# A change to a kernel

A Trainium2 kernel in raw Bass. Each change is traced through the code before it is run; then its result is given, and at the end why.

## The inputs

From the reference program:

~~~python
D_MODEL = 1024
BATCH = 1
SEQ = 256
DEPTH = 1
HEAD_DIM = 64
N_HEADS = D_MODEL // HEAD_DIM
N_HEADS_SB = N_HEADS // 2
N_HEADS_DIL = N_HEADS - N_HEADS_SB
D_SB = N_HEADS_SB * HEAD_DIM
D_DIL = N_HEADS_DIL * HEAD_DIM
DIL_PATTERNS = ((128, 1), (512, 4), (2048, 16))
BLOCK = 128
N_BUCKETS = 32
MAX_DISTANCE = 2048
N_EXPERTS = 16
N_GROUPS = 4
EXPERTS_PER_GROUP = N_EXPERTS // N_GROUPS
TOP_K = 2
D_FF_EXPERT = 1024
ALPHA = (2.0 * DEPTH) ** 0.25
BETA = (8.0 * DEPTH) ** -0.25
LN_EPS = 1e-5
NEG_INF = -1e30
CTX_LEN = 256
GRID_W = 64
N_RET_HEADS = 4
RET_QK_DIM = 256
RET_V_DIM = 512
RET_CHUNK = 128
N_MLA_HEADS = 8
MLA_Q_RANK = 384
MLA_KV_RANK = 256
MLA_QK_NOPE = 128
MLA_QK_ROPE = 64
MLA_V_DIM = 128
Q_BLOCK = 128
N_EXPERTS_2 = 32
TOP_K_2 = 4
D_FF_EXPERT_2 = D_MODEL
SWIGLU_LIMIT = 7.0
SWIGLU_ALPHA = 1.702
MOE_BLOCK = 128
ROPE_BASE = 10000.0
EPS = 1e-6
_drawn_inputs = setup_inputs
def setup_inputs(seed=0):
    out = dict(first_inputs(seed))
    for name, value in second_inputs(seed + 1).items():
        if name != "x":
            out[name + "_2"] = value
    return out
def setup_inputs(seed=0):
    import zlib
    import numpy as np
    out = dict(_drawn_inputs(seed))
    spreads = {}
    factors = {'b_router': 5.929,
     'norm1_g_2': 7.927,
     'norm2_g_2': 3.806,
     'ada_b_2': 3.651,
     'mla_q_norm_g_2': 8.0,
     'mla_w_uq_2': 3.077,
     'mla_kv_norm_g_2': 8.0,
     'router_b_2': 6.555,
     'exp_b_gu_2': 22.782,
     'exp_b_down_2': 64.0,
     'final_norm_g_2': 8.149}
    for name, (base, spread) in spreads.items():
        noise = np.random.default_rng([zlib.crc32(name.encode()), seed]).standard_normal(out[name].shape)
        drawn = base * np.exp(spread * noise) if base else spread * noise
        out[name] = __import__('jax').numpy.asarray(drawn.astype(out[name].dtype))
    for name, factor in factors.items():
        out[name] = (out[name] * factor).astype(out[name].dtype)
    return out
~~~

## The kernel

This version passes the check below. Parts that the changes do not touch are left out, as marked.

~~~python
import math
from contextlib import ExitStack
import numpy as np
import concourse.bass as bass
from concourse import mybir
F32 = mybir.dt.float32
I32 = mybir.dt.int32
ALU = mybir.AluOpType
ACT = mybir.ActivationFunctionType
AX_X = mybir.AxisListType.X
P = 128
T = 256
TC = T // P
D = 1024
KC = D // P
# ... lines 16 to 20 left out
CAP = 64
FF = 1024
E1, TOP1, GRP = 16, 2, 4
E2, TOP2 = 32, 4
# ... lines 25 to 31 left out
MH, QR, KVR, NOPE, ROPE, MV = 8, 384, 256, 128, 64, 128
# ... lines 33 to 44 left out
for _name, _rows in (("g_sb", 4), ("g_dil", 4), ("n1g", 8), ("n2g", 8), ("qng", 3), ("kvg", 2), ("c", 8),
                     ("cctx", 8), ("ada_b", 48), ("ln1g", 8), ("ln1b", 8)):
# ... lines 47 to 91 left out
def two_block_kernel(nc, a, consts, bias_rows, out):
    with ExitStack() as ctx:
# ... lines 94 to 96 left out
        def S(name):
            if name not in sems:
                sems[name] = ctx.enter_context(nc.semaphore(name))
            return sems[name]
        def stage(name):
            if name in DVE_STAGES:
                return S("dve_stage"), DVE_STAGES.index(name) + 1
            return S("act_stage"), ACT_STAGES.index(name) + 1
# ... lines 105 to 109 left out
        rw1 = sb("rw1", KC * 32)
        rw2 = sb("rw2", KC * 32)
        rb1 = sb("rb1", E1)
        rb2 = sb("rb2", E2)
# ... lines 114 to 118 left out
        misc = sb("misc", 768)
# ... lines 120 to 124 left out
        junk = sb("junk", 512)
        table = sb("table", NB2 + 1, I32)
        rwsh = misc[:, 0:512].rearrange("p (m c) -> p m c", m=2)
        banks = [ctx.enter_context(nc.psum_tensor(f"bank{i}", [P, 512], F32)) for i in range(8)]
# ... lines 129 to 139 left out
        ident, ones, before, suffix, flip = C("ident"), C("ones"), C("before"), C("suffix"), C("flip")
# ... lines 141 to 156 left out
        xgT = B(3, 512)
# ... lines 158 to 162 left out
        xg_rows = B(5, 512)
# ... lines 164 to 197 left out
        mergedT = B(2).rearrange("p (k t) -> p k t", k=KC)
# ... lines 199 to 201 left out
        nT = B(1).rearrange("p (k t) -> p k t", k=KC)
        x3T = B(3).rearrange("p (k t) -> p k t", k=KC)
        mod_bc = B(5).rearrange("p (w d) -> p w d", w=2)
        h2_rows = B(1).rearrange("p (t d) -> p t d", t=TC)
        bgu_rows = pool[0:E2, 8 * BUF:9 * BUF]
# ... lines 207 to 259 left out
        def moe_units(m, e):
            if m == "m1":
# ... lines 262 to 266 left out
        def moe_slot(m, j):
            return part(m, j, 2, 2048) if m == "m2" and j < 4 else part(m, j, 4, 1024)
        MOE = {"m1": (E1, NB1), "m2": (E2, NB2)}
        PLACE = {"a": (0, 1, 2, 3, 4, 5), "m1": (2, 3, 4, 5, 0, 1), "b": (2, 3, 4, 0, 1), "m2": (5, 1, 2, 3, 4, 0)}
        BEFORE = {"a": {}, "m1": {j: ("a", len(units_a) - 6 + j) for j in range(SLOTS)},
                  "b": {n: ("m1", j) for n, j in enumerate((0, 1, 2, 4, 5))},
                  "m2": {j: ("b", len(units_b) - 6 + j) for j in range(1, SLOTS)}}
        def zero_rows(m):
# ... lines 275 to 280 stand in the diff
            E, NB = MOE[m]
            at = 0
            got = []
            for rows, n in ((P, 2 * E), (P, 2 * E), (P, 2 * E), (E, 1), (E, T), (E, T), (E, NB), (E, NB)):
# ... lines 285 to 288 left out
        def open_tile(pe, name, bank=None, among=8):
            if bank is None:
                bank = turn[0] % among
                turn[0] += 1
            tiles[name] = (bank, uses[bank])
            if uses[bank]:
                pe.wait_ge(S(f"bank_free{bank}"), uses[bank])
            uses[bank] += 1
            return banks[bank]
        def filled(ins, name):
            ins.then_inc(S(f"bank_full{tiles[name][0]}"), 1)
        def tile(eng, name):
            bank, use = tiles[name]
            eng.wait_ge(S(f"bank_full{bank}"), use + 1)
            return banks[bank]
# ... lines 304 to 311 left out
        def freed(ins, name):
            ins.then_inc(S(f"bank_free{tiles[name][0]}"), 1)
        block = ctx.enter_context(nc.Block())
        @block.tensor
        def _(pe):
# ... lines 317 to 321 left out
            def transposes(name, src, pairs, among=8, first=0, at=None):
                for cp in range(first, first + pairs):
                    ps = open_tile(pe, (name, cp), bank=None if at is None else at[cp - first], among=among)
                    for c in range(2):
                        for t in range(TC):
                            i = tp(ps[:, c * T + t * P:c * T + t * P + P],
                                   src[:, t, (2 * cp + c) * P:(2 * cp + c + 1) * P], ident)
                    filled(i, (name, cp))
            def by_columns(name, phase, n, w, src, among=8, last=True):
                landed(phase, n)
                for mp_ in range(2):
                    ps = open_tile(pe, (name, mp_), among=among)
                    for m in range(2):
                        for k in range(KC):
                            i = mm(ps[:, m * T:(m + 1) * T], w[:, k, (2 * mp_ + m) * P:(2 * mp_ + m + 1) * P],
                                   src[:, k, :], start=(k == 0), stop=(k == KC - 1))
# ... lines 338 to 401 left out
            def in_columns(kind, mp_):
# ... lines 403 to 406 left out
                for m in range(2):
                    for k in range(KC):
                        i = mm(ps[:, m * T:(m + 1) * T], w[:, k, (2 * mp_ + m) * P:(2 * mp_ + m + 1) * P], xT[:, k, :],
                               start=(k == 0), stop=(k == KC - 1))
# ... lines 411 to 413 left out
            def in_values(kind):
                by_rows([(kind, t) for t in range(TC)], "a", UA[kind], part("a", UA[kind], KC, 512), [(xT, t) for t in range(TC)],
                        512, among=4)
            def ada_round(q):
                if q == 0:
                    pe.wait_ge(*stage("silc_ready"))
                ps = open_tile(pe, ("ada", q), bank=4)
# ... lines 421 to 436 left out
            def sb_suffix(p):
                pe.wait_ge(S("sb_softplus"), p + 1)
                for j, h in enumerate((2 * p, 2 * p + 1)):
# ... lines 440 to 442 left out
                    mm(ps[:, 128:256], ones, sp[:, 256:384], start=False, stop=False, skip_group_check=True)
                    filled(mm(ps[:, 256:384], suffix, sp[:, 256:384], start=False, stop=True, skip_group_check=True),
                           ("R", h))
            sb_o = [open_tile(pe, ("sb_o", t), bank=6 + t) for t in range(TC)]
            def sb_values(p):
                pe.wait_ge(S("sb_weights"), p + 1)
                for j, h in enumerate((2 * p, 2 * p + 1)):
                    w = sb_work[:, p % 2, 3, j * 384:(j + 1) * 384]
                    c = slice(h * HD, (h + 1) * HD)
# ... lines 452 to 490 left out
            def logits(m, srcT, t, w, gs=(0, 1)):
                E, _ = MOE[m]
                ps = banks[tiles[m, "logits", t][0]]
                for g in gs:
                    for k in range(4 * g, 4 * g + 4):
# ... lines 496 to 508 stand in the diff
                    for f in range(2):
                        Y = open_tile(pe, (m, "Y", t, f), bank=4 + 2 * t + f)
                        zeros = zero_rows(m)[0:CAP, :].bitcast(mybir.dt.bfloat16)
                        mm(Y[:, :], zeros[:, 0:P], zeros[:, 0:512], start=True, stop=False, skip_group_check=True)
# ... lines 513 to 526 left out
            dl_o = [open_tile(pe, ("dl_o", t), bank=(5, 7)[t]) for t in range(TC)]
            def dl_values(h):
                pe.wait_ge(S("dl_pT_ready"), h + 1)
                c = slice(h * HD, (h + 1) * HD)
# ... lines 531 to 556 left out
            for t in range(TC):
                for f in range(2):
                    open_tile(pe, ("wo1", t, f), bank=2 * t + f)
            half_proj("wo1", "a", WOUT0, yT, 0, 0, (0, 1), range(4))
            half_proj("wo1", "a", WOUT0, yT, 1, 0, (0, 1), range(4), last=True)
# ... lines 562 to 567 stand in the diff
            half_proj("wo1", "a", WOUT0, yT, 1, 1, (0,), range(4))
            half_proj("wo1", "a", WOUT0, yT, 1, 1, (1,), range(4), last=True)
            def moe(m, src):
                E, NB = MOE[m]
                sel, gate, posm, nb, selT, gateT, bsel, rnd = route_parts(m)
                XG, G, U, DN = banks[0:4]
# ... lines 574 to 576 left out
                half = [slice(f * CAP, (f + 1) * CAP) for f in range(2)]
                def gather():
                    for t in range(TC):
                        for f in range(2):
                            i = mm(XG[half[f], :], pick[:, t, :], src[:, t, f * 512:(f + 1) * 512], start=(t == 0), stop=(t == TC - 1))
                    i.then_inc(S(f"{m}_rowed"), 1)
                def turn_gathered():
                    for c in range(4):
                        i = tp(XG[:, c * P:(c + 1) * P], xg_rows[:, c * P:(c + 1) * P], ident)
                    i.then_inc(S(f"{m}_gathered"), 1)
                def biases():
                    for w, dst in ((0, G), (1, U)):
                        for f in range(2):
                            at = w * FF + f * 512
                            i = mm(dst[half[f], :], this_expert, bgu_rows[:, at:at + 512], start=True, stop=False)
                    i.then_inc(S(f"{m}_biased"), 1)
                def product(dst, chunks, j):
                    for k in range(4):
                        kk = 4 * (j % 2) + k
                        for f in range(2):
                            i = mm(dst[half[f], :], chunks[kk], weights[j][:, k, f * 512:(f + 1) * 512],
                                   start=(kk == 0), stop=(kk == KC - 1))
                    i.then_inc(S(f"{m}_used"), 1)
                def both_products(chunks, j):
                    for w, dst in ((0, G), (1, U)):
                        for k in range(2):
                            for f in range(2):
                                at = w * FF + f * 512
                                i = mm(dst[half[f], :], chunks[2 * j + k], weights[j][:, k, at:at + 512],
                                       start=False, stop=(j == 3 and k == 1))
                    i.then_inc(S(f"{m}_used"), 1)
                def scatter(last=False):
                    for t in range(TC):
                        for f in range(2):
                            i = mm(Y[t, f][:, :], put[half[f], t * P:(t + 1) * P], y_slot[half[f], :],
# ... lines 612 to 620 left out
                def turn_put():
                    for t in range(TC):
                        i = tp(XG[:, t * P:(t + 1) * P], pick_g[:, t, :, :], ident)
                    i.then_inc(S(f"{m}_put_ps"), 1)
                token_chunks, hid_chunks = ([w[:, c * P + f * CAP:c * P + (f + 1) * CAP] for f in range(2) for c in range(4)]
                                            for w in (xgT, hidT))
                biased = m == "m2"
# ... lines 628 to 633 left out
                ps = open_tile(pe, (m, "pos"), bank=3)
                mm(ps[0:E, 2 * E:2 * E + 1], sel[:, 0:E], ones[:, 0:1], start=True, stop=False)
                mm(ps[0:E, 2 * E:2 * E + 1], sel[:, E:2 * E], ones[:, 0:1], start=False, stop=True)
                mm(ps[:, 0:E], before, sel[:, 0:E], start=True, stop=True)
                mm(ps[:, E:2 * E], ones, sel[:, 0:E], start=True, stop=False)
# ... lines 639 to 646 left out
                ps = open_tile(pe, (m, "start"), bank=1)
                filled(mm(ps[0:E, 0:1], before[0:E, 0:E], nb, start=True, stop=True), (m, "start"))
                ps = open_tile(pe, (m, "turned"), bank=3)
                for t in range(TC):
# ... lines 651 to 657 stand in the diff
                if biased:
# ... lines 659 to 665 stand in the diff
                ps = open_tile(pe, (m, "table"), bank=3)
                mm(ps[0:1, 2 * TC * NB:2 * TC * NB + NB], C("pidx", E), bsel, start=True, stop=True)
                mm(ps[0:1, 2 * TC * NB + NB:2 * TC * NB + NB + 1], nb, ones[0:E, 0:1], start=True, stop=True)
                for t in range(TC):
                    mm(ps[:, t * NB:(t + 1) * NB], selT[:, t * P:(t + 1) * P], bsel, start=True, stop=False)
                    mm(ps[:, t * NB:(t + 1) * NB], ones[0:E, :], rnd, start=False, stop=True)
# ... lines 672 to 679 left out
                with pe.Fori(0, n - 1) as i:
                    pe.wait_ge(S(f"{m}_y_slot"), i + 1)
                    pe.wait_ge(S(f"{m}_put"), i + 1)
                    scatter()
                    pe.wait_ge(S(f"{m}_pick"), i + 2)
# ... lines 685 to 691 stand in the diff
                        biases()
                    pe.wait_ge(S(f"{m}_hidT"), i + 1)
                    for j in (4, 5):
# ... lines 695 to 701 stand in the diff
                        up(j)
                pe.wait_ge(S(f"{m}_y_slot"), n)
                pe.wait_ge(S(f"{m}_put"), n)
                scatter()
# ... lines 706 to 717 left out
            for t in range(TC):
                for g in range(2):
                    pe.wait_ge(S("n1_ready"), 2 * t + g + 1)
                    turn_half("nT", n1_rows, t, g, 2 * t + g)
                if t == 0:
                    start_sums("m1")
                open_tile(pe, ("m1", "logits", t), bank=t)
# ... lines 725 to 731 stand in the diff
                    for g in range(2):
                        ps = open_tile(pe, (name, t, g))
                        for c in range(4):
                            i = tp(ps[:, c * P:(c + 1) * P], srcT[:, 4 * g + c, t * P:(t + 1) * P], ident)
                        filled(i, (name, t, g))
            pe.wait_ge(S("ctxT_ready"), 8)
            for u in range(2):
                n = UB["rk", u]
                by_columns(("kc", u), "b", n, part("b", n, KC, 512), ctxT, last=False)
# ... lines 741 to 744 left out
            for kind in ("rk", "rq"):
                for u in range(2):
                    n = UB[kind, u]
                    by_rows([(kind, u, t) for t in range(TC)], "b", n, part("b", n, KC, 512), [(latT, t) for t in range(TC)],
# ... lines 749 to 757 left out
            def scores(h):
                for jp in range(2):
                    ps = open_tile(pe, ("S", h, jp))
                    for j in range(2):
                        for c in range(2):
                            at = (2 * jp + j) * P
                            i = mm(ps[:, j * T:(j + 1) * T], rkT[:, 2 * h + c, at:at + P], rqT[:, 2 * h + c, :],
# ... lines 765 to 767 left out
            for h in range(RH):
                n = UB["rg", h]
                by_rows([("rg", h, t) for t in range(TC)], "b", n, part("b", n, KC, RV), [(latT, t) for t in range(TC)], RV)
# ... lines 771 to 773 left out
                for g in range(4):
                    ps = open_tile(pe, ("u", h, g))
                    for c in range(2):
                        k = 2 * g + c
                        for j in range(4):
                            i = mm(ps[:, c * T:(c + 1) * T], in_rows[:, j, k * P:(k + 1) * P], dec2[:, j, :], start=(j == 0), stop=(j == 3))
# ... lines 780 to 784 left out
                w = part("b", n, KC, RV)
                pe.wait_ge(S("uT_ready"), 4 * h + 4)
                for t in range(TC):
                    ps = open_tile(pe, ("ro", h, t))
                    for k in range(KC):
                        i = mm(ps[:, :], uT[h % 2][:, k, t * P:(t + 1) * P], w[:, k, :], start=(k == 0), stop=(k == KC - 1))
# ... lines 791 to 793 left out
            for u in range(2):
                n = UB["gr", u]
                by_rows([("gr", u, t) for t in range(TC)], "b", n, part("b", n, KC, 512), [(latT, t) for t in range(TC)], 512)
            n = UB["cq"]
            by_rows([("cq", t) for t in range(TC)], "b", n, part("b", n, KC, QR), [(latT, t) for t in range(TC)], QR)
            n = UB["ck"]
            by_rows([("ck", j) for j in range(4)], "b", n, part("b", n, KC, CKR), both, CKR)
            for u in range(2):
                n = UB["gm", u]
                by_rows([("gm", u, t) for t in range(TC)], "b", n, part("b", n, KC, 512), [(latT, t) for t in range(TC)], 512)
            pe.wait_ge(S("cqn_ready"), 2)
            for name, cs in ((("cqT", 0), (0, 1)), (("cqT", 1), (2,))):
                ps = open_tile(pe, name)
                for c in cs:
                    for t in range(TC):
                        i = tp(ps[:, (c % 2) * T + t * P:(c % 2) * T + (t + 1) * P], cqn[:, t, c * P:(c + 1) * P], ident)
# ... lines 810 to 879 left out
            def mla_logits(p):
# ... lines 881 to 884 left out
                for e in range(2):
                    half = slice(e * ROPE, (e + 1) * ROPE)
# ... lines 887 to 946 left out
            open_tile(pe, ("m2", "logits", 0), bank=2)
# ... lines 948 to 952 left out
            open_tile(pe, ("m2", "logits", 1), bank=3)
# ... lines 954 to 999 left out
        def _(pool_eng):
# ... lines 1001 to 1018 left out
            nc.gpsimd.memset(rw1[:, :], 0.0).then_inc(S("root_set"), 1)
# ... lines 1020 to 1062 left out
        def _(act):
            af = nc.scalar.activation
            chain = [0]
            def link(ins):
                chain[0] += 1
                ins.then_inc(S("act_chain"), 1)
                act.wait_ge(S("act_chain"), chain[0])
            def evac(dst, name, view, sem, scale=1.0, func=ACT.Copy):
# ... lines 1071 to 1089 left out
            af(silc[:, :, 0:2].rearrange("p k v -> p v k"), vecT[:, lo:lo + 2 * KC].rearrange("p (v k) -> p v k", v=2),
               ACT.Silu).then_inc(stage("silc_ready")[0], 1)
            def sb_log(p):
# ... lines 1093 to 1096 left out
                link(af(e, zm, ACT.Abs))
                link(af(e, e, ACT.Exp, scale=-1.0))
                af(e, e, ACT.Ln, bias=1.0).then_inc(S("sb_log"), 1)
            def sb_exp(p):
# ... lines 1101 to 1103 left out
                af(sb_work[:, p % 2, 3, :], sb_work[:, p % 2, 0, :], ACT.Exp).then_inc(S("sb_weights"), 1)
# ... lines 1105 to 1126 left out
            for h in range(HEADS):
# ... lines 1128 to 1135 left out
                af(dl_p[:, h % 2, 0:256], ps[:, 0:256], ACT.Exp, bias=nmx[:, h, 0:1],
                   accum_out=den[:, h, 0:1]).then_inc(S("dl_exp"), 1)
                af(dl_p[:, h % 2, 256:384], ps[:, 256:384], ACT.Exp, bias=nmx[:, h, 1:2],
                   accum_out=den[:, h, 1:2]).then_inc(S("dl_exp"), 1)
                act.wait_ge(S("dl_exp"), 2 * h + 2)
                freed(act.nop(), ("L", h))
            ss = stat[:, 32:36]
            act.wait_ge(S("ld_ctx"), 16)
            for t in range(TC):
                i = af(B(2, 1024, 1024 * t), ctx_rows[:, t, :], ACT.Square, accum_out=ss[:, t:t + 1])
            i.then_inc(stage("ctx_ss")[0], 1)
            act.wait_ge(*stage("mod_ready"))
            for cp in range(4):
                ps = tile(act, ("cT", cp))
                for c in range(2):
                    k = 2 * cp + c
                    i = af(ctxT[:, k, :], ps[:, c * T:(c + 1) * T], ACT.Identity, scale=sc1[:, 2 * k + 1:2 * k + 2],
# ... lines 1153 to 1155 left out
                freed(act.nop(), ("cT", cp))
# ... lines 1157 to 1161 left out
            def moe(m):
                XG, G, _, DN = banks[0:4]
                if m == "m1":
                    lined, natural = (w.rearrange(o, c=4) for w, o in ((xg_rows, "p (c q) -> p q c"), (XG[:, :], "p (q c) -> p q c")))
                else:
                    lined, natural = (w.rearrange(o, j=2, c=2) for w, o in ((xg_rows, "p (j c q) -> p j q c"),
# ... lines 1168 to 1173 stand in the diff
                        act.wait_ge(S(f"{m}_hid"), i + 1)
                        af(act_g, G[:, :], ACT.Silu).then_inc(S(f"{m}_act"), 1)
                    else:
                        act.wait_ge(S(f"{m}_gate"), i + 1)
                        act.wait_ge(S(f"{m}_hid"), i + 1)
                        af(act_g, gate_1, ACT.Sigmoid, scale=SWIGLU).then_inc(S(f"{m}_act"), 1)
                def down_out(i):
                    act.wait_ge(S(f"{m}_used"), SLOTS * i + 12)
# ... lines 1182 to 1188 stand in the diff
                    activated(i)
                    act.wait_ge(S(f"{m}_rowed"), i + 2)
                    rows_out()
                    down_out(i)
# ... lines 1193 to 1195 left out
            e1 = route_parts("m1")[1]
            af(e1, e1, ACT.Exp).then_inc(stage("m1_exp")[0], 1)
            moe("m1")
            act.wait_ge(*stage("x2_ready"))
            for t in range(TC):
                i = af(B(3, 1024, 1024 * t), x_rows[:, t, :], ACT.Square, accum_out=ss[:, 2 + t:3 + t])
            i.then_inc(stage("x2_ss")[0], 1)
            act.wait_ge(S("ld_router"), 16 * 6)
            link(af(lg[:, 8:16], decay[:, :], ACT.Abs))
            link(af(lg[:, 8:16], lg[:, 8:16], ACT.Exp, scale=-1.0))
            af(lg[:, 8:16], lg[:, 8:16], ACT.Ln, bias=1.0).then_inc(stage("decay_log")[0], 1)
            def ret_decay(h):
# ... lines 1208 to 1210 left out
                for j in range(2):
                    u = P * (1 - j)
                    span = slice(u, u + T)
                    lag = C("lag")[:, span]
                    af(dec[:, j, :], lag, ACT.Exp, scale=lg[:, h:h + 1], bias=lg[:, 16 + h:17 + h])
                    af(dec2[:, j, :], lag, ACT.Exp, scale=lg[:, 28 + h:29 + h], bias=lg[:, 20 + h:21 + h])
                    af(dec[:, 2 + j, :], lagf[:, span], ACT.Exp, scale=lg[:, h:h + 1])
                    i = af(dec2[:, 2 + j, :], lagb[:, span], ACT.Exp, scale=lg[:, 4 + h:5 + h])
                i.then_inc(S("ret_decays"), 1)
            for u in range(2):
                for mp_ in range(2):
                    evac(rkT[:, 4 * u + 2 * mp_:4 * u + 2 * mp_ + 2, 0:T], (("kc", u), mp_), two, "rkT_ready", RQK ** -0.5)
# ... lines 1223 to 1228 left out
            for cp in range(4):
                evac(rkT[:, 2 * cp:2 * cp + 2, T:2 * T], ("rkT", cp), two, "rkT_ready", RQK ** -0.5)
# ... lines 1231 to 1234 left out
            for h in range(RH):
# ... lines 1236 to 1243 left out
                for t in range(TC):
                    ps = tile(act, ("ro", h, t))
                    af(junk[:, :], ps[:, :], ACT.Square, accum_out=rss[:, 2 * h + t:2 * h + t + 1]).then_inc(S("ret_ss"), 1)
# ... lines 1247 to 1251 left out
            for t in range(TC):
                ps = tile(act, ("cq", t))
                af(junk[:, 0:QR], ps[:, 0:QR], ACT.Square, accum_out=mss[:, t:t + 1]).then_inc(S("mla_ss"), 1)
                act.wait_ge(S("mla_ss"), t + 1)
            for j in range(4):
                ps = tile(act, ("ck", j))
                af(junk[:, 0:KVR], ps[:, 0:KVR], ACT.Square, accum_out=mss[:, 2 + j:3 + j]).then_inc(S("mla_ss"), 1)
# ... lines 1259 to 1298 left out
            for j in range(8):
                to = (gate_bc, mod_bc)[j // 4]
# ... lines 1301 to 1309 left out
            def gate_exp(t):
                act.wait_ge(*stage(f"m2_shift{t}"))
                to, L = (w[:, t * E2:(t + 1) * E2] for w in (route_parts("m2")[1], rt_logits("m2")))
                af(to, L, ACT.Exp, bias=stat[:, 110 + t:111 + t]).then_inc(stage(f"m2_exp{t}")[0], 1)
# ... lines 1314 to 1324 left out
            for t in range(TC):
                act.wait_ge(*stage(("x4_half", "x4_ready")[t]))
                af(B(3, 1024, 1024 * t), y_rows2[:, t, :], ACT.Square, accum_out=stat[:, 84 + t:85 + t]).then_inc(stage(f"x4_ss{t}")[0], 1)
        @block.vector
        def _(dve):
# ... lines 1330 to 1334 left out
            def link(ins):
                chain[0] += 1
                ins.then_inc(S("dve_chain"), 1)
                dve.wait_ge(S("dve_chain"), chain[0])
# ... lines 1339 to 1343 left out
            def rsqrt(x, scale, eps, meanwhile=None):
                chain_root[0] += 1
                r = root[:, 0:x.shape[1]]
                ts(r, x, scale, eps, ALU.mult, ALU.add).then_inc(S("root_asked"), 1)
# ... lines 1348 to 1378 left out
            def sb_softplus(p):
                dve.wait_ge(S("sb_log"), p + 1)
                w = sb_work[:, p % 2]
                stt(w[:, 2, :], w[:, 0, :], 0.0, w[:, 1, :], ALU.max, ALU.add).then_inc(S("sb_softplus"), 1)
# ... lines 1383 to 1392 left out
            def conditioning(q):
# ... lines 1394 to 1396 left out
                for w in range(2):
                    to = m3[:, 16 * q:16 * (q + 1), w].rearrange("p (g c) -> p g c", g=4)
# ... lines 1399 to 1414 left out
            def dl_max(h):
                ps = tile(dve, ("L", h))
                v.tensor_reduce(nmx[:, h, 0:1], ps[:, 0:256], AX_X, ALU.max, negate=True)
                v.tensor_reduce(nmx[:, h, 1:2], ps[:, 256:384], AX_X, ALU.max, negate=True).then_inc(S("dl_max"), 1)
            def dl_copy(h):
# ... lines 1420 to 1423 left out
                freed(dve.nop(), ("pT", h))
                dve.nop().then_inc(S("dl_pT_ready"), 1)
            for t in range(TC):
                ps = tile(dve, ("sb_o", t))
                link(v.tensor_copy(y_rows[:, t, 0:512], ps[:, :]))
                freed(dve.nop(), ("sb_o", t))
# ... lines 1430 to 1433 left out
            def head_squares(w):
                link(tt(sq[:, :, w], heads[:, :, w], heads[:, :, w], ALU.mult))
                link(v.tensor_reduce(sums[w].rearrange("p (t h) -> p t h", t=TC), sq[:, :, w], AX_X, ALU.add))
# ... lines 1437 to 1443 left out
            def heads_in_columns(*cps):
                for cp in cps:
                    ps = tile(dve, ("yT", cp))
                    for c in range(2):
                        k = 2 * cp + c
                        mark(ts(yT[:, k, :], ps[:, c * T:(c + 1) * T], vecT[:, g0 + k:g0 + k + 1], None, ALU.mult),
                             "yT_ready")
                    freed(dve.nop(), ("yT", cp))
            def ask_root(x, scale, eps):
                chain_root[0] += 1
                ts(root[:, 0:x.shape[1]], x, scale, eps, ALU.mult, ALU.add).then_inc(S("root_asked"), 1)
# ... lines 1455 to 1476 left out
            for t in range(TC):
# ... lines 1478 to 1480 left out
                freed(dve.nop(), ("dl_o", t))
            def meanwhile():
                n2 = VEC["n2g"]
                link(stt(sc2[:, :], m3[:, 32:40, 0], 1.0, vecT[:, n2[0]:n2[1]], ALU.add, ALU.mult))
                dve.wait_ge(S("ld_router"), 16 * 6)
                g1, b1 = (vecT[:, VEC[name][0]:VEC[name][1]] for name in ("ln1g", "ln1b"))
                for i, w, scale, shift in ((0, rw1, g1, b1), (1, rw2, sc2[:, :], m3[:, 24:32, 0])):
                    w3 = w[:, :].rearrange("p (k e) -> p k e", k=KC)
                    link(tt(rwsh[:, i, :].rearrange("p (k e) -> p k e", k=KC), w3, bcast(shift, 32), ALU.mult))
                    link(tt(w3, w3, bcast(scale, 32), ALU.mult))
                mark(dve.nop(), "consts_ready")
# ... lines 1492 to 1496 left out
            dve.wait_ge(*stage("ctx_ss"))
            rsqrt(ss[:, 0:2], 1.0 / D, RMS_EPS)
            for t in range(TC):
# ... lines 1500 to 1505 stand in the diff
            mean_var = stat[:, 88:88 + 2 * TC].rearrange("p (t w) -> p t w", w=2)
            def layer_norm(rows, gb, sem):
                st = stat[:, 96:108]
# ... lines 1509 to 1513 left out
                for t in range(TC):
                    link(stt(rows[:, t, :], rows[:, t, :], mean_var[:, t, 0:1], gb[:, 0, :], ALU.subtract, ALU.mult))
                    link(stt(rows[:, t, :], rows[:, t, :], mean_var[:, t, 1:2], gb[:, 1, :], ALU.mult, ALU.add))
                mark(dve.nop(), sem)
            def layered_rows(t):
                link(tt(x_rows[:, t, :], n1_rows[:, t, :], ln1[:, 0, :], ALU.mult))
                tt(x_rows[:, t, :], x_rows[:, t, :], ln1[:, 1, :], ALU.add).then_inc(S("m1_rows_made"), 1)
            for t in range(TC):
                st = stat[:, 96:108]
                for f in range(2):
                    ps = tile(dve, ("wo1", t, f))
                    xs = x_rows[:, t, f * 512:(f + 1) * 512]
                    link(stt(xs, xs, ALPHA, ps[:, :], ALU.mult, ALU.add))
                    freed(dve.nop(), ("wo1", t, f))
# ... lines 1528 to 1531 left out
                link(v.bn_aggr(mean_var[:, t, :], st))
                rsqrt(mean_var[:, t, 1:2], 1.0, LN_EPS)
                for f in range(2):
# ... lines 1535 to 1544 stand in the diff
            link(tt(tie4, row4.unsqueeze(1).to_broadcast([P, 4, 4]), bcast(row4, 4), ALU.is_lt))
            link(ts(first4, row4, -1.0, 4.0, ALU.mult, ALU.add))
            def choose_groups():
                m, E, G = "m1", E1, E1 // GRP
                sel, gate = route_parts(m)[:2]
                L = rt_logits(m)
# ... lines 1551 to 1556 left out
                for t in range(TC):
                    ps = tile(dve, (m, "logits", t))
                    link(tt(L3[:, t, :], ps[:, 0:E], rb1[:, :], ALU.add))
                    freed(dve.nop(), (m, "logits", t))
                link(v.tensor_reduce(mx, L3, AX_X, ALU.max))
# ... lines 1562 to 1568 left out
                link(tt(gt, gt, eq, ALU.add))
                link(v.tensor_reduce(sg, gt, AX_X, ALU.add))
# ... lines 1571 to 1573 left out
                link(v.tensor_reduce(gs, hg, AX_X, ALU.add))
                link(v.tensor_reduce(mx, gs3, AX_X, ALU.max))
                link(tt(hit3, gs3, bcast(mx, G), ALU.is_equal))
                link(tt(hit3, hit3, first4.unsqueeze(1).to_broadcast([P, TC, G]), ALU.mult))
                link(v.tensor_reduce(mx, hit3, AX_X, ALU.max))
# ... lines 1579 to 1581 left out
                link(v.tensor_reduce(mx, gate3, AX_X, ALU.add))
# ... lines 1583 to 1585 left out
            def choose_one(t):
                E = E2
                L = rt_logits("m2")[:, t * E:(t + 1) * E]
                left = B(9, E, 1152 + t * E)
                top = top8[:, 8 * t:8 * t + 8]
                ps = tile(dve, ("m2", "logits", t))
                link(stt(L, ps[:, 0:E], stat[:, 108 + t:109 + t], rb2[:, :], ALU.mult, ALU.add))
                freed(dve.nop(), ("m2", "logits", t))
# ... lines 1594 to 1597 left out
            def choose_four():
                m, E = "m2", E2
# ... lines 1600 to 1606 left out
                link(v.tensor_reduce(mx, gate3, AX_X, ALU.add))
                link(v.reciprocal(mx, mx))
                mark(tt(gate3, gate3, bcast(mx, E), ALU.mult), "m2_chosen")
            def moe(m):
                E, NB = MOE[m]
                sel, gate, posm, nb, selT, gateT, bsel, rnd = route_parts(m)
                XG, G, U, DN = banks[0:4]
# ... lines 1614 to 1623 left out
                def gathered():
                    v.tensor_copy(xgT, XG[:, :]).then_inc(S(f"{m}_xgT"), 1)
                def expert(column):
                    v.tensor_copy(this_expert, column.to_broadcast([E2, CAP])).then_inc(S("m2_expert"), 1)
                ps = tile(dve, (m, "pos"))
                cnt, first, last = (stat[0:E, 90 + i:91 + i] for i in range(3))
                link(stt(posm, sel, 1e6, ps[:, 0:2 * E], ALU.mult, ALU.add))
                link(ts(posm, posm, -1e6, None, ALU.add))
                picks([posm[:, t * E:t * E + 1] for t in range(TC)])
                link(v.tensor_copy(cnt, ps[0:E, 2 * E:2 * E + 1]))
                freed(dve.nop(), (m, "pos"))
                link(ts(nb, C("pidx", E), 0.0, None, ALU.is_equal))
                link(stt(nb, cnt, 0.0, nb, ALU.is_gt, ALU.max))
                for r in range(1, T // CAP):
                    link(stt(nb, cnt, float(CAP * r), nb, ALU.is_gt, ALU.add))
                mark(dve.nop(), f"{m}_placed")
# ... lines 1640 to 1645 stand in the diff
                link(tt(last, first, nb, ALU.add))
                places = C("iota", E)[:, 0:NB]
                link(ts(rnd, places, first, None, ALU.is_ge))
                link(stt(bsel, places, last, rnd, ALU.is_lt, ALU.mult))
# ... lines 1650 to 1656 stand in the diff
                if m == "m2":
                    link(v.tensor_copy(put[0:E2, :], ps[0:E, T:2 * T]))
                    v.tensor_copy(put[CAP:CAP + E2, :], ps[0:E, T:2 * T]).then_inc(S(f"{m}_put"), 1)
                    dve.wait_ge(S(f"{m}_put"), 1)
                freed(dve.nop(), (m, "turned"))
# ... lines 1662 to 1667 left out
                freed(dve.nop(), (m, "table"))
# ... lines 1669 to 1675 left out
                def hidden(i):
                    if m == "m1":
# ... lines 1678 to 1680 left out
                    else:
# ... lines 1682 to 1687 left out
                        stt(hid_lined, natural(up_1), 1.0, natural(gate_1), ALU.add, ALU.mult).then_inc(S(f"{m}_hid"), 1)
                    dve.wait_ge(S(f"{m}_turned"), i + 1)
                    v.tensor_copy(hidT, DN[:, :]).then_inc(S(f"{m}_hidT"), 1)
                def place(i):
                    dve.wait_ge(S(f"{m}_put_ps"), i + 2)
                    v.tensor_copy(put, XG[:, 0:T]).then_inc(S(f"{m}_put"), 1)
                with dve.Fori(0, n - 1) as i:
                    dve.wait_ge(S(f"{m}_rowed"), i + 1)
                    picks([pos3[:, t, bass.ds(i + 1, 1)] for t in range(TC)])
                    hold(i)
                    if m == "m2":
# ... lines 1699 to 1701 left out
                    dve.wait_ge(S(f"{m}_gathered"), i + 2)
                    gathered()
# ... lines 1704 to 1709 left out
            moe("m1")
            for t in range(TC):
                for f in range(2):
                    ps = tile(dve, ("m1", "Y", t, f))
                    xs = x_rows[:, t, f * 512:(f + 1) * 512]
                    link(stt(xs, xs, ALPHA, ps[:, :], ALU.mult, ALU.add))
                    freed(dve.nop(), ("m1", "Y", t, f))
# ... lines 1717 to 1722 left out
            for cp in range(4):
                ps = tile(dve, ("lT", cp))
                for c in range(2):
                    k = 2 * cp + c
                    mark(ts(latT[:, k, :], ps[:, c * T:(c + 1) * T], sc1[:, 2 * k:2 * k + 1], mod[:, 2 * k:2 * k + 1],
                            ALU.mult, ALU.add), "latT_ready")
                freed(dve.nop(), ("lT", cp))
            dve.wait_ge(*stage("decay_log"))
            link(stt(lg[:, 0:8], decay[:, :], 0.0, lg[:, 8:16], ALU.min, ALU.subtract))
            link(ts(lg[:, 16:24], lg[:, 0:8], float(T), None, ALU.mult))
# ... lines 1733 to 1761 left out
                    ps = tile(dve, ("S", h, jp))
# ... lines 1763 to 1869 left out
            def third_root(t):
# ... lines 1871 to 1875 left out
                stt(root[:, 0:1], ss3[:, 1:2], 1.0 / D, ss3[:, 0:1], ALU.mult, ALU.add).then_inc(S("root_asked"), 1)
                dve.wait_ge(S("root_given"), chain_root[0])
                link(v.tensor_copy(stat[:, 108 + t:109 + t], root[:, 0:1]))
                stt(h2_rows[:, t, :], h2_rows[:, t, :], stat[:, 108 + t:109 + t], mod_bc[:, 1, :], ALU.mult, ALU.add).then_inc(S("m2_rows_made"), 1)
            third(0, 0)
            v.memset(zero_rows("m2"), 0.0).then_inc(S("m2_sums_zero"), 1)
# ... lines 1882 to 1894 left out
                    ps = tile(dve, ("m2", "Y", t, f))
# ... lines 1896 to 1924 left out
~~~

## The check

Each version is built for the chip and then run in the instruction-level simulator with its race detector on. The run must end, and the outputs must be finite and agree with the reference within bounds. A version can fail by a data race, a semaphore race, a deadlock, NaN or inf, wrong values, a read of memory that it has not written, or a refusal by the build. The simulator fills memory that was never written with NaN and refuses most reads of bytes that still belong to an earlier tile.

## Change 1, to the kernel above

~~~diff
--- before.py
+++ after.py
@@ -275,6 +275,12 @@
             return y_slot if m == "m1" else hid
         def scratch_of(m):
             return B(8) if m == "m1" else B(9)
+        def first_halves(m, XG, j):
+            if m == "m1":
+                to, of = xg_rows.rearrange("p (c q) -> p q c", c=4), XG[:, :].rearrange("p (q c) -> p q c", c=4)
+                return to[:, 64 * j:64 * j + 64, :], of[:, 64 * j:64 * j + 64, :]
+            half = slice(256 * j, 256 * j + 256)
+            return (xg_rows[:, half].rearrange("p (c q) -> p q c", c=2), XG[:, half].rearrange("p (q c) -> p q c", c=2))
         def rt_logits(m):
             return scratch_of(m)[:, 1024:1024 + TC * MOE[m][0]]
         def route_parts(m):
@@ -496,13 +502,10 @@
                         i = mm(ps[:, 0:E], srcT[:, k, t * P:(t + 1) * P], w[:, k * 32:k * 32 + E], start=(k == 0), stop=(k == KC - 1))
                 if gs[-1] == 1:
                     filled(i, (m, "logits", t))
-            def constants(m, w, E):
-                if m == "m1":
-                    pe.wait_ge(*stage("consts_ready"))
-                ps = open_tile(pe, (m, "const"), bank=3)
-                for k in range(KC):
-                    i = mm(ps[:, 0:E], ones, rwsh[:, int(m == "m2"), 32 * k:32 * k + E], start=(k == 0), stop=(k == KC - 1))
-                filled(i, (m, "const"))
+            def constants():
+                pe.wait_ge(*stage("consts_ready"))
+                ps = open_tile(pe, "const", bank=7)
+                filled(mm(ps[:, :], ones, misc[:, 0:512], start=True, stop=True), "const")
             def start_sums(m):
                 pe.wait_ge(S(f"{m}_sums_zero"), 1)
                 for t in range(TC):
@@ -562,6 +565,7 @@
             pe.wait_ge(*stage("y_ready"))
             transposes("yT", y_rows, 2, first=2, at=(4, 6))
             pe.wait_ge(S("yT_ready"), 8)
+            constants()
             half_proj("wo1", "a", WOUT0, yT, 0, 1, (0, 1), range(4))
             pe.wait_ge(*stage("ctxn_ready"))
             transposes("cT", ctx_rows, 4, at=(4, 5, 6, 7))
@@ -651,7 +655,7 @@
                     tp(ps[0:E, t * P:(t + 1) * P], posm[:, t * E:(t + 1) * E], ident)
                     i = tp(ps[0:E, T + t * P:T + (t + 1) * P], gate[:, t * E:(t + 1) * E], ident)
                 filled(i, (m, "turned"))
-                pe.wait_ge(S(f"{m}_rows"), 1)
+                pe.wait_ge(S(f"{m}_rows"), 2)
                 turn_gathered()
                 for b in (1, 2):
                     pe.wait_ge(S(f"bank_free{b}"), uses[b])
@@ -659,7 +663,7 @@
                     pe.wait_ge(S("ld_moe_bias"), 48)
                     pe.wait_ge(S("m2_expert"), 1)
                     biases()
-                pe.wait_ge(S(f"{m}_xgT"), 1)
+                pe.wait_ge(S(f"{m}_xgT"), 2)
                 pe.wait_ge(full[0], 16)
                 up(0)
                 pe.wait_ge(*stage(f"{m}_laid"))
@@ -685,7 +689,7 @@
                     gather()
                     pe.wait_ge(S(f"{m}_hid"), i + 2)
                     turn_hidden()
-                    pe.wait_ge(S(f"{m}_rows"), i + 2)
+                    pe.wait_ge(S(f"{m}_rows"), i + 3)
                     turn_gathered()
                     if biased:
                         pe.wait_ge(S("m2_expert"), i + 2)
@@ -695,7 +699,7 @@
                         pe.wait_ge(full[j], 16 * i + 16)
                         product(DN, hid_chunks, j)
                     pe.wait_ge(S(f"{m}_pick_g"), i + 1)
-                    pe.wait_ge(S(f"{m}_xgT"), i + 2)
+                    pe.wait_ge(S(f"{m}_xgT"), i + 3)
                     turn_put()
                     for j in range(4):
                         pe.wait_ge(full[j], 16 * i + 32)
@@ -725,7 +729,6 @@
                 for g in range(2):
                     pe.wait_ge(S("nT_ready"), 2 * t + g + 1)
                     logits("m1", nT, t, rw1, gs=(g,))
-                constants(("m1", "m2")[t], (rw1, rw2)[t], (E1, E2)[t])
             moe("m1", x_rows)
             def turn_back(name, srcT):
                 for t in range(TC):
@@ -1168,6 +1171,11 @@
                                                                             (XG[:, :], "p (j q c) -> p j q c")))
                 def rows_out():
                     af(lined, natural, ACT.Copy).then_inc(S(f"{m}_rows"), 1)
+                def first_rows_out():
+                    to, of = first_halves(m, XG, 0)
+                    af(to, of, ACT.Copy).then_inc(S(f"{m}_rows"), 1)
+                    act.wait_ge(S(f"{m}_gathered"), 1)
+                    af(xgT[:, 0:256], XG[:, 0:256], ACT.Copy).then_inc(S(f"{m}_xgT"), 1)
                 def activated(i):
                     if m == "m1":
                         act.wait_ge(S(f"{m}_used"), SLOTS * i + 8)
@@ -1182,7 +1190,7 @@
                     act.wait_ge(S(f"{m}_scattered"), i + 1)
                     act.activation(y_slot, DN[:, :], ACT.Copy).then_inc(S(f"{m}_y_slot"), 1)
                 act.wait_ge(S(f"{m}_rowed"), 1)
-                rows_out()
+                first_rows_out()
                 act.wait_ge(*stage(f"{m}_table"))
                 n = act.value_load(table[0:1, NB2:NB2 + 1], min_val=2, max_val=MOE[m][1] - 1)
                 with act.Fori(0, n - 1) as i:
@@ -1500,6 +1508,12 @@
                 link(ts(ctx_rows[:, t, :], ctx_rows[:, t, :], ss[:, t:t + 1], None, ALU.mult))
             mark(dve.nop(), "ctxn_ready")
             v.memset(y_slot, 0.0).then_inc(S("m1_sums_zero"), 1)
+            ps = tile(dve, "const")
+            for i, (rb, E) in enumerate(((rb1, E1), (rb2, E2))):
+                sums_of = ps[:, 256 * i:256 * i + 256].rearrange("p (k e) -> p e k", k=KC)[:, 0:E, :]
+                link(v.tensor_reduce(junk[:, T:T + E], sums_of, AX_X, ALU.add))
+                link(tt(rb[:, :], junk[:, T:T + E], rb[:, :], ALU.add))
+            freed(dve.nop(), "const")
             v.memset(put, 0.0).then_inc(S("m1_put"), 1)
             def layer_stats(rows, t, f, st):
                 link(v.bn_stats(st[:, 6 * f:6 * f + 6], rows[:, t, f * 512:(f + 1) * 512]))
@@ -1535,10 +1549,6 @@
                     c = slice(f * 512, (f + 1) * 512)
                     mark(ts(n1_rows[:, t, c], x_rows[:, t, c], mean_var[:, t, 0:1], mean_var[:, t, 1:2], ALU.subtract, ALU.mult), "n1_ready")
             layered_rows(1)
-            for m, rb, E in (("m1", rb1, E1), ("m2", rb2, E2)):
-                ps = tile(dve, (m, "const"))
-                link(tt(rb[:, :], ps[:, 0:E], rb[:, :], ALU.add))
-                freed(dve.nop(), (m, "const"))
             tie4 = B(7, 16, 1024).rearrange("p (i j) -> p i j", i=4)
             first4 = B(7, 4, 1040)
             row4 = C("iota")[:, 0:4]
@@ -1640,6 +1650,9 @@
                 dve.nop().then_inc(S(f"{m}_hid"), 1)
                 if m == "m2":
                     expert(ident[0:E2, 0:1])
+                to, of = first_halves(m, XG, 1)
+                dve.wait_ge(S(f"{m}_rowed"), 1)
+                v.tensor_copy(to, of).then_inc(S(f"{m}_rows"), 1)
                 ps = tile(dve, (m, "start"))
                 link(v.tensor_copy(first, ps[0:E, 0:1]))
                 freed(dve.nop(), (m, "start"))
@@ -1650,7 +1663,7 @@
                 link(ts(rnd, places, first, -float(CAP), ALU.subtract, ALU.mult))
                 link(tt(rnd, rnd, bsel, ALU.mult))
                 dve.wait_ge(S(f"{m}_gathered"), 1)
-                gathered()
+                v.tensor_copy(xgT[:, 256:512], XG[:, 256:512]).then_inc(S(f"{m}_xgT"), 1)
                 ps = tile(dve, (m, "turned"))
                 link(v.tensor_copy(selT, ps[0:E, 0:T]))
                 mark(v.tensor_copy(gateT, ps[0:E, T:2 * T]), f"{m}_laid")
~~~

### Trace

1. Hunks in order.
- `first_halves` returns half j of `xg_rows` and XG (bank 0).
- `constants` becomes one 512-column matmul from `misc` into bank 7, replacing two bank-3 tiles. It is called before the second wo1 half.
- PE waits rise: `_rows` to 2 and i+3, `_xgT` to 2 and i+3. The old `constants(...)` calls go.
- ACT gains `first_rows_out`, which copies half 0 of XG, waits `_gathered` 1, then copies XG[:, 0:256] to `xgT`.
- DVE reduces the const tile into `rb1` and `rb2` through `junk[:, 256:256+E]`, and the old const reads go.
- DVE copies half 1 after `_rowed` 1, and copies XG[:, 256:512] to `xgT` after `_gathered` 1.

2. Do the m1 halves equal the old permutation? The old map is xg_rows[c*128+q] = XG[4q+c]. Half j takes q = 64j..64j+63, so XG columns 256j..256j+255 go to 64 places in each of four chunks. Both sides are [128, 64, 4], and j = 0, 1 covers all 512 columns once.

3. For m2 the old map is xg_rows[256j+128c+q] = XG[256j+2q+c]. The new slices give "(c q)" against "(q c)" with c=2 inside 256 columns, which is the same map. The fp32 PSUM reads and SBUF writes are legal on ACT and DVE.

4. Semaphore `_rows`: ACT adds 1 and DVE adds 1. `pe.wait_ge(S(f"{m}_rows"), 2)` therefore needs both. ACT's next increment is in its loop behind `_rowed` i+2, whose gather PE issues after this wait, so it cannot stand in for the DVE half. Trip 0 waits for 3 = 2 + one loop copy, trip 1 for 4, and trip n-2 for n+1. These totals agree.

5. Semaphore `_xgT`: one from ACT, one from DVE, then one per DVE loop `gathered()`. PE waits for 2 before `up(0)` and for 3 in trip 0, 4 in trip 1, n+1 in the last. The loop increment needs `_gathered` i+2, which follows PE's first wait, so increments cannot swap roles.

6. Could the new waits form a cycle? DVE waits `_rowed` 1 before reading "start". The gather must stand in the unprinted lines before "start", because turn_gathered follows directly and uses its result. DVE has issued its picks and the placed stage by then. ACT waits `_gathered` 1, which needs PE and the DVE half copy, and that copy waits on no ACT step. The printed lines close no cycle.

7. Constants input: `misc[:, 0:512]` is exactly `rwsh`, two groups of 256. `meanwhile` writes all 8*32 columns in each group before `consts_ready`. Matmul column 256i+32k+e is the partition sum of the shifted weights. Viewing it as "p (k e) -> p e k" and reducing X over k = 8 gives [128, E], what the eight accumulating matmuls gave. 512 fp32 fit one bank, and no unwritten column is read.

8. `rb1` and `rb2` are read earlier now. DVE has already waited `ld_router` 96 in `meanwhile`. That the six loads include the biases is in left-out lines. The reduce and add are both linked, so same-engine read-after-write is closed. Other users of `junk` at this time are partly unprinted; the printed ACT ones are much later.

9. Bank 7: the const open waits for the `dl_o` release, which DVE gives without const. cT's fourth tile takes bank 7 next and waits for const to be freed. DVE frees it after `ctxn_ready`, the `y_slot` memset and the linked reductions, none of which needs cT. Bank 3's counts are generated by `open_tile`, so losing two uses stays consistent.

10. The removed DVE const reads also waited for PE after both `n1_rows` transpose groups. The next DVE write is `tie4`, B(7) from 1024. If `n1_rows` lived in B(7), that write could meet the transposes of t=1. Its placement is left out, so this remains open and carries no verdict.

11. SBUF halves: ACT and DVE write disjoint `xg_rows` columns, and disjoint `xgT` columns 0:256 and 256:512. ACT's `xgT` write comes after `_gathered`, which follows both row copies and PE's earlier work.

12. PSUM engine pairing: XG is all of bank 0. ACT issues `af(to, of, ACT.Copy)` after `_rowed` 1, and DVE issues `v.tensor_copy(to, of)` after `_rowed` 1. No wait orders one against the other. They cover all 128 partitions of the same bank.

13. The second pair is tighter. After `_gathered` 1, ACT reads XG[:, 0:256] and DVE reads XG[:, 256:512]. Both are released by the same PE increment, and DVE is held back only by its short linked chain. Does column disjointness separate them? The Trainium skill's PSUM page says any two different engines on one bank and quadrant at once raise PSUM_COLLISION. It includes ScalarE reads against VectorE reads at disjoint columns, with wrong read data. Nothing in the code closes this. Previously ACT alone read the rows, and DVE alone read the transposes.

14. Later writes to bank 0 are safe: PE has waited `_rows` 2 before transposing and `_xgT` 2 before going further.

15. Weighing: the maps, counts, const sum and waits hold. The unordered ACT/DVE pair on bank 0 is the first fault met, in m1 and again in m2. Its doubt is that both are reads, which a detector looking only for bytes written would let through. The `tie4` placement is a lesser unresolved risk of the same class. The forecast is a PSUM bank conflict.

Verdict before the run: it fails with a data race (chance of passing: 46 in 100).

### Result

The version failed with a data race.

~~~text
PsumBankConflict: PSUM bank conflict (core 0): Activation READ(bank0) and the earlier DVE READ(bank0) both use PSUM bank 0, partitions 0-31, and nothing orders them: the earlier instruction is DVE instruction #154 and engine Activation is only synchronized with DVE instructions through #147.
Prior Instruction I-4360 : DVE TensorCopy wait:S[m1_rowed]>=1 out=[dt.float32@pool_set+10304:[[22528, 128], [1, 64], [128, 4]]] in=[dt.float32@bank0_set+256:[[512, 128], [1, 256]]]  update:S[m1_rows]++1
Current Instruction I-3160 : ACT Activation wait:S[m1_rowed]>=1 out=[dt.float32@pool_set+10240:[[22528, 128], [1, 64], [128, 4]]] in=[dt.float32@bank0_set:[[512, 128], [1, 256]], 0, 1, 0] func=ActivationFunctionType.Copy  update:S[m1_rows]++1
~~~

## Trying a fix

Step 12 found this fault: I-4360 (DVE, bank 0 from +256) and I-3160 (ACT) both wait only for `m1_rowed` 1. Step 13's `xgT` pair has the same slip. Each DVE read must follow ACT's; ACT's existing increments of `_rows` and `_xgT` supply that.

~~~diff
--- before.py
+++ after.py
@@ -1653,4 +1653,5 @@
                 to, of = first_halves(m, XG, 1)
                 dve.wait_ge(S(f"{m}_rowed"), 1)
+                dve.wait_ge(S(f"{m}_rows"), 1)
                 v.tensor_copy(to, of).then_inc(S(f"{m}_rows"), 1)
                 ps = tile(dve, (m, "start"))
@@ -1664,4 +1665,5 @@
                 link(tt(rnd, rnd, bsel, ALU.mult))
                 dve.wait_ge(S(f"{m}_gathered"), 1)
+                dve.wait_ge(S(f"{m}_xgT"), 1)
                 v.tensor_copy(xgT[:, 256:512], XG[:, 256:512]).then_inc(S(f"{m}_xgT"), 1)
                 ps = tile(dve, (m, "turned"))
~~~

Only ACT can supply the first `_rows` and `_xgT` increments, since DVE's own follow its waits, so both bank 0 pairs become ordered, in m1 and m2. No total changes. ACT's row copy needs only the gather, and its `xgT` copy needs the DVE row copy that stands earlier, so no cycle closes. The remaining risk is a later hidden fault, likely in m2's buffers or left-out lines; it weighs little. Chance of passing: 87 in 100.

The patched version passed the check.

The run confirms that ordering both bank 0 pairs passes, in m1 and m2; the patched version was not run on a chip. The patch cures the fault and keeps both splits, but gives up the overlap of ACT's and DVE's reads. The wait on `{m}_xgT` was not tested alone. ACT could be the one to wait for DVE's increments instead; no run tried that order.

## Why change 1 failed

The rule is in the message and on the Trainium skill's PSUM page: ScalarE and VectorE reads of one bank × quadrant count as a collision when nothing orders them (the message) or when they happen at once (the page), even at disjoint columns. Before the change, ACT alone read the rows, and DVE's first read of XG in `moe` came after `{m}_gathered`, which PE raised after waiting for `{m}_rows`. A chip would be harmed whenever the two reads overlap in time: the page reports PSUM_COLLISION and mostly wrong data for colliding reads.

The trace in hindsight. The forecast was right. Step 12 decided it by naming the exact pair, and step 13 supplied the rule.

Recounted, the `_rows` and `_xgT` waits of 2, then 3 up to n+1, hold, and the patched version keeps them.

The doubt in step 15, that a detector might let two reads through, is settled: it reports READ against READ. No run shows the second pair of step 13 or the m2 repeat failing; the patched version orders them too.

Step 10 rested on the left-out placement of `n1_rows`, and step 8 partly on left-out loads and `junk` users. The patched version keeps the `tie4` order, the early bias sums and the bank 7 const tile, so the simulator finds no fault in them. Step 6 inferred the gather's position from left-out lines.

To carry over. When a PSUM evacuation is split between ScalarE and VectorE, check that a semaphore orders the two accesses or that they use different banks or quadrants; disjoint columns of one bank do not separate them, even when both only read.
